# A change to a kernel

A Trainium2 kernel in Tile. Each change is traced through the code before it is run; then its result is given, and at the end why.

## The inputs

From the reference program:

~~~python
D_MODEL = 2048
BATCH = 1
SEQ = 256
DEPTH = 2
N_MIXERS = 2
N_RGLRU = (DEPTH + 1) // 2
N_RWKV = DEPTH // 2
D_FF = 4 * D_MODEL
D_RNN = D_MODEL
RG_HEADS = 8
RG_BLOCK = D_RNN // RG_HEADS
CONV_W = 4
RG_C = 8.0
RW_HEAD = 64
RW_HEADS = D_MODEL // RW_HEAD
DECAY_LORA = 96
AAA_LORA = 96
GATE_LORA = 256
RMS_EPS = 1e-6
GN_EPS = 64e-5
kernel_name = 'hybrid_rglru_rwkv7_sqrelu_trunk'
~~~

## The kernel

This version passes the check below. Parts that the changes do not touch are left out, as marked.

~~~python
import math
from contextlib import ExitStack
import numpy as np
import concourse.bass as bass
import concourse.tile as tile
from concourse import mybir
from concourse._compat import with_exitstack
F32 = mybir.dt.float32
F32R = mybir.dt.float32r
AF = mybir.ActivationFunctionType
ALU = mybir.AluOpType
PSUM = bass.MemoryType.PSUM
P = 128
D = 2048
NF = D // P
NP = NF // 2
S = 256
T = 64
NCH = S // T
DECAY = 0.5 * math.exp(-0.5)
RMS_EPS = 1e-6
GN_EPS = 64e-5
KK_EPS2 = 1e-24
VECS = [
    "g_mix0", "g_mlp0", "g_mix1", "g_mlp1", "g_fin",
    "cw0", "cw1", "cw2", "cw3", "cb", "gxb", "gab", "lam",
    "mu0", "mu1", "mu2", "mu3", "mu4", "mu5",
    "w0", "a0", "k_k", "k_a", "r_k", "ln_g", "ln_b",
]
DERIVED = ["hgx", "hga", "c", "nc", "hw0", "ha0", "kah", "kam", "nkk"]
TAP = None
def tap(nc, name, ap):
    if TAP is not None and name in TAP:
        nc.gpsimd.dma_start(out=TAP[name], in_=ap)
class Lanes:
    def __init__(self):
        self.lanes = {}
    def add(self, lane, gen):
        self.lanes.setdefault(lane, []).append(gen)
    def step(self, only=None):
        for lane in [only] if only else list(self.lanes):
            q = self.lanes.get(lane, [])
            while q:
                try:
                    next(q[0])
                    break
                except StopIteration:
                    q.pop(0)
    def drain(self, *lanes):
        while any(self.lanes.get(n) for n in lanes or self.lanes):
            for lane in lanes or list(self.lanes):
                self.step(lane)
@with_exitstack
def trunk(ctx: ExitStack, tc: tile.TileContext, A: dict, out: bass.AP):
    nc = tc.nc
    act, dve, pe = nc.scalar.activation, nc.vector, nc.tensor
    def pool(name, side="left"):
        return tc.tile_pool(name=name, bufs=1, side=side, reuse_waits="tile")
    cp = ctx.enter_context(tc.tile_pool(name="cp", bufs=1))
    wp = ctx.enter_context(tc.tile_pool(name="wp", bufs=1))
    pp = ctx.enter_context(tc.tile_pool(name="pp", bufs=2, space=PSUM))
    dp = ctx.enter_context(tc.tile_pool(name="dp", bufs=1, space=bass.MemoryType.DRAM))
    hs0 = ExitStack()
    hp = hs0.enter_context(pool("h0", "right"))
    h = [hp.tile([P, 4, S], F32, name=f"h_{q}") for q in range(4)]
    for q in range(4):
        nc.sync.dma_start(out=h[q], in_=A["x"][:, 4 * q : 4 * q + 4, :])
    V = cp.tile([P, len(VECS), NF], F32, name="V")
    nc.gpsimd.dma_start(out=V, in_=A["vecs"])
    K128 = cp.tile([P, 6, P], F32, name="K128")
    nc.gpsimd.dma_start(out=K128, in_=A["k128"])
    ident, center, ones_d, ones_h = (K128[:, i, :] for i in range(4))
    smask = K128[:, 4:6, :]
    cmask = cp.tile([P, S], F32, name="cmask")
    nc.gpsimd.dma_start(out=cmask, in_=A["cmask"])
    eps = cp.tile([P, 2], F32, name="eps")
    dve.memset(eps[:, 0:1], RMS_EPS)
    dve.memset(eps[:, 1:2], GN_EPS)
    heads2 = ones_h[:, 0 : 2 * T : T]
    def vec(name, f):
        i = VECS.index(name)
        return V[:, i, f : f + 1]
    Dv = cp.tile([P, len(DERIVED), NF], F32, name="Dv")
    def der(name, f=None):
        i = DERIVED.index(name)
        return Dv[:, i, :] if f is None else Dv[:, i, f : f + 1]
    def vall(name):
        return V[:, VECS.index(name), :]
    def derive():
        dve.tensor_scalar(der("hgx"), vall("gxb"), 0.5, None, op0=ALU.mult)
        dve.tensor_scalar(der("hga"), vall("gab"), 0.5, None, op0=ALU.mult)
        dve.tensor_scalar(der("hw0"), vall("w0"), 0.5, None, op0=ALU.mult)
        dve.tensor_scalar(der("ha0"), vall("a0"), 0.5, None, op0=ALU.mult)
        dve.tensor_scalar(der("kah"), vall("k_a"), 0.5, None, op0=ALU.mult)
        dve.tensor_scalar(der("kam"), vall("k_a"), -0.5, 1.0, op0=ALU.mult, op1=ALU.add)
        dve.tensor_scalar(der("nkk"), vall("k_k"), -0.5, None, op0=ALU.mult)
        lt = cp.tile([P, 5, NF], F32, name="lt")
        lam = vall("lam")
        dve.scalar_tensor_tensor(lt[:, 0], lam, -1.0, lam, op0=ALU.mult, op1=ALU.max)
        act(lt[:, 1], lt[:, 0], AF.Exp, scale=-1.0)
        dve.tensor_scalar(lt[:, 2], lt[:, 1], 2.0, None, op0=ALU.add)
        dve.reciprocal(out=lt[:, 3], in_=lt[:, 2])
        dve.tensor_tensor(out=lt[:, 1], in0=lt[:, 1], in1=lt[:, 3], op=ALU.mult)
        dve.tensor_tensor(out=lt[:, 2], in0=lt[:, 1], in1=lt[:, 1], op=ALU.mult)
        dve.memset(lt[:, 3], 1.0 / 19.0)
        for i in range(8, -1, -1):
            dve.tensor_tensor(out=lt[:, 3], in0=lt[:, 3], in1=lt[:, 2], op=ALU.mult)
            dve.tensor_scalar(lt[:, 3], lt[:, 3], 1.0 / (2 * i + 1), None, op0=ALU.add)
        dve.tensor_tensor(out=lt[:, 3], in0=lt[:, 3], in1=lt[:, 1], op=ALU.mult)
        dve.tensor_scalar(lt[:, 0], lam, 0.0, None, op0=ALU.min)
        dve.scalar_tensor_tensor(lt[:, 4], lt[:, 3], -2.0, lt[:, 0], op0=ALU.mult, op1=ALU.add)
        dve.tensor_scalar(der("c"), lt[:, 4], -4.0, None, op0=ALU.mult)
        dve.tensor_scalar(der("nc"), lt[:, 4], 4.0, None, op0=ALU.mult)
    lanes = Lanes()
    def split_w(src, cols, name):
        raw = wp.tile([P, cols], F32, tag="raw", bufs=3, name=f"raw_{name}")
        nc.sync.dma_start(out=raw, in_=src)
        hi = wp.tile([P, cols], F32R, tag="hi", bufs=2, name=f"hi_{name}")
        nc.scalar.copy(out=hi, in_=raw)
        lo = wp.tile([P, cols], F32R, tag="lo", bufs=2, name=f"lo_{name}")
        dve.tensor_tensor(out=lo, in0=raw, in1=hi.bitcast(F32), op=ALU.subtract)
        return hi, lo
    def split_x(hi, lo, src):
        nc.scalar.copy(out=hi, in_=src)
        dve.tensor_tensor(out=lo, in0=src, in1=hi.bitcast(F32), op=ALU.subtract)
    def mm3(ps, whi, wlo, xhl, start, stop):
        pe.matmul(ps, lhsT=whi, rhs=xhl[:, 0:S], start=start, stop=False)
        pe.matmul(ps, lhsT=whi, rhs=xhl[:, S : 2 * S], start=False, stop=False)
        pe.matmul(ps, lhsT=wlo, rhs=xhl[:, 0:S], start=False, stop=stop)
    def linear_steps(ps, wd, ops, name):
        n = len(ops)
        for ch in range(n // 8):
            hi, lo = split_w(wd[ch], 8 * P, f"{name}_{ch}")
            for k in range(8):
                i = ch * 8 + k
                mm3(ps, hi[:, k * P : (k + 1) * P], lo[:, k * P : (k + 1) * P], ops[i], i == 0, i == n - 1)
            yield
    def linear(wd, pairs, ops, name, evict, rate=1.0):
        due = 0.0
        for p in pairs:
            ps = pp.tile([P, 2, S], F32, tag="lin", name=f"ps_{name}_{p}")
            for j in range(2):
                for _ in linear_steps(ps[:, j, :], wd[2 * p + j], ops, f"{name}_{2 * p + j}"):
                    due += rate
                    while due >= 1.0:
                        lanes.step()
                        due -= 1.0
            evict(p, ps)
    def ops_of(tiles):
        return [t[:, j, :] for t in tiles for j in range(2)]
    def hpair(p):
        return h[p // 2][:, 2 * (p % 2) : 2 * (p % 2) + 2, :]
    class SumSq:
        def __init__(self, pool, name):
            self.pool, self.name, self.n = pool, name, 0
            self.acc = pool.tile([P, 2, S], F32, tag="ssacc", name=f"acc_{name}")
        def add(self, hp):
            if self.n == 0:
                act(self.acc, hp, AF.Square)
            else:
                sq = self.pool.tile([P, 2, S], F32, tag="sq", bufs=2, name=f"sq_{self.name}_{self.n}")
                act(sq, hp, AF.Square)
                dve.tensor_tensor(out=self.acc, in0=self.acc, in1=sq, op=ALU.add)
            self.n += 1
        def mean(self):
            ps = pp.tile([P, S], F32, tag="sm", name=f"ms_{self.name}")
            for j in range(2):
                pe.matmul(ps, lhsT=ones_d, rhs=self.acc[:, j, :], start=j == 0, stop=j == 1)
            return ps
    def rstd_of(ms, pool, name):
        r = pool.tile([P, S], F32, tag="rstd", name=f"rstd_{name}")
        act(r, ms, AF.Sqrt, bias=eps[:, 0:1])
        dve.reciprocal(out=r, in_=r)
        return r
    def bc2(x):
        return x.unsqueeze(1).to_broadcast([P, 2, S])
    def scaled_op(o, gname, p):
        for j in range(2):
            f = 2 * p + j
            act(o[:, j, 0:S], hpair(p)[:, j, :], AF.Copy, scale=vec(gname, f))
            dve.scalar_tensor_tensor(
                o[:, j, S:], hpair(p)[:, j, :], vec(gname, f), o[:, j, 0:S].bitcast(F32),
                op0=ALU.mult, op1=ALU.subtract,
            )
    with ExitStack() as st:
        op = st.enter_context(pool("rgo"))
        tp = st.enter_context(pool("rgt"))
        xt = [op.tile([P, 2, 2 * S], F32R, name=f"rgx_{p}") for p in range(NP)]
        yt = [op.tile([P, 2, 2 * S], F32R, name=f"rgy_{p}") for p in range(NP)]
        ss = SumSq(tp, "rg")
        for p in range(NP):
            scaled_op(xt[p], "g_mix0", p)
            ss.add(hpair(p))
        xops = ops_of(xt)
        rstd = rstd_of(ss.mean(), tp, "rg")
        derive()
        def t2(tag, hd, bufs=2):
            return tp.tile([P, 2, S], F32, tag=tag, bufs=bufs, name=f"{tag}_{hd}")
        gates = {}
        def lru(hd, rp):
            rc = t2("rc", hd)
# ... lines 202 to 210 left out
            ro = tp.tile([P, 2, 2 * S], F32R, tag="ro", bufs=2, name=f"ro_{hd}")
            split_x(ro[:, :, 0:S], ro[:, :, S:], rc)
            yield
            hi, lo = split_w(A["gxa"][hd], 2 * 2 * 2 * P, f"gxa_{hd}")
            psx = pp.tile([P, 4, S], F32, tag="big", name=f"psx_{hd}")
            for m in (2, 3, 0, 1):
                for k in range(2):
                    o = (m // 2) * 4 * P + k * 2 * P + (m % 2) * P
                    mm3(psx[:, m, :], hi[:, o : o + P], lo[:, o : o + P], ro[:, k, :], k == 0, k == 1)
            yield
            ti, tr, tl, aa = (t2(n, hd) for n in ("ti", "tr", "tl", "aa"))
# ... lines 222 to 240 left out
            dve.tensor_tensor(out=tr, in0=tr, in1=gates[hd], op=ALU.mult)
            yield
            split_x(yt[hd][:, :, 0:S], yt[hd][:, :, S:], tr)
        def rec_out(hd, ps):
            rp = tp.tile([P, 2, S + 4], F32, tag="rp", bufs=2, name=f"rp_{hd}")
            nc.gpsimd.memset(rp[:, :, 0:4], 0.0)
            dve.tensor_tensor(out=rp[:, :, 4:], in0=ps, in1=bc2(rstd), op=ALU.mult)
            lanes.add("lru", lru(hd, rp))
        def gate_out(hd, ps):
            gates[hd] = t2("gg", hd, 3)
            dve.tensor_tensor(out=gates[hd], in0=ps, in1=bc2(rstd), op=ALU.mult)
            act(gates[hd], gates[hd], AF.Gelu_apprx_tanh)
        for hd in range(NP):
            linear(A["w_in"][NF:], [hd], xops, "rec", rec_out)
            linear(A["w_in"], [hd], xops, "gate", gate_out)
        lanes.drain()
        def rg_out(p, ps):
            dve.tensor_tensor(out=hpair(p), in0=hpair(p), in1=ps, op=ALU.add)
        linear(A["rg_out"], range(NP), ops_of(yt), "rgout", rg_out)
    for q in range(4):
        tap(nc, f"h1_{q}", h[q])
    def mlp(i):
        with ExitStack() as st:
            op = st.enter_context(pool(f"mo{i}"))
            tp = st.enter_context(pool(f"mt{i}"))
            ss = SumSq(tp, f"mlp{i}")
            xt = []
            for p in range(NP):
                xt.append(op.tile([P, 2, 2 * S], F32R, name=f"mx{i}_{p}"))
                scaled_op(xt[p], f"g_mlp{i}", p)
                ss.add(hpair(p))
            xops = ops_of(xt)
            ms = ss.mean()
            r2 = tp.tile([P, S], F32, tag="r2", name=f"r2_{i}")
            dve.tensor_scalar(r2, ms, RMS_EPS, None, op0=ALU.add)
            dve.reciprocal(out=r2, in_=r2)
            for q in range(4):
                at = []
                def up_out(p, ps):
                    s = tp.tile([P, 2, S], F32, tag="s", bufs=2, name=f"s_{i}_{p}")
                    act(s, ps, AF.Relu)
                    dve.tensor_tensor(out=s, in0=s, in1=s, op=ALU.mult)
                    at.append(op.tile([P, 2, 2 * S], F32R, tag="ao", bufs=16, name=f"ao_{i}_{p}"))
                    split_x(at[-1][:, :, 0:S], at[-1][:, :, S:], s)
                def down_out(p, ps):
                    t = tp.tile([P, 2, S], F32, tag="t", bufs=2, name=f"t_{i}_{q}_{p}")
                    dve.tensor_tensor(out=t, in0=ps, in1=bc2(r2), op=ALU.mult)
                    dve.tensor_tensor(out=hpair(p), in0=hpair(p), in1=t, op=ALU.add)
                linear(A["up"][i], range(8 * q, 8 * q + 8), xops, f"up{i}", up_out)
                linear(A["down"][i][:, 2 * q : 2 * q + 2], range(NP), ops_of(at), f"dn{i}_{q}", down_out)
    mlp(0)
    for q in range(4):
        tap(nc, f"h2_{q}", h[q])
    hD = [dp.tile([P, 4, S], F32, name=f"hD_{q}") for q in range(4)]
    kD, vD, tD = ([dp.tile([P, 2, S], F32, name=f"{n}_{p}") for p in range(NP)] for n in ("kD", "vD", "tD"))
    scD, zrD, bkD, vtD = [], [], [], []
    for hf in range(2):
        scD.append(dp.tile([P, NCH, 8, 2, P], F32, name=f"scD_{hf}"))
        zrD.append(dp.tile([P, NCH, 8, P], F32, name=f"zrD_{hf}"))
        bkD.append(dp.tile([P, NCH - 1, 8, P], F32, name=f"bkD_{hf}"))
        vtD.append(dp.tile([S, 8, P], F32, name=f"vtD_{hf}"))
    rw = ExitStack()
    kp = rw.enter_context(pool("rwk"))
    hid = kp.tile([P, 4, 2 * S], F32R, name="hid")
    PT = [kp.tile([P, 8, NCH], F32, name=f"PT_{hf}") for hf in range(2)]
    SS = [kp.tile([P, 8, 2, 2], F32, name=f"SS_{hf}") for hf in range(2)]
    n_o, n_x, n_t = 12, 8, 11
    def ot(name, dt=F32R):
        return kp.tile([P, 2, 2 * S], dt, tag="o", bufs=n_o, name=name)
    def xt_(name, shape):
        return kp.tile(shape, F32, tag="x", bufs=n_x, name=name)
    def tt_(name, shape, dt=F32):
        return kp.tile(shape, dt, tag="t", bufs=n_t, name=name)
    nst = ExitStack()
    npool = nst.enter_context(pool("rwn"))
    ss = SumSq(npool, "rw")
    for p in range(NP):
        ss.add(hpair(p))
    for q in range(4):
        nc.gpsimd.dma_start(out=hD[q], in_=h[q])
    rstd = rstd_of(ss.mean(), npool, "rw")
    xn = [xt_(f"xn_{q}", [P, 4, S]) for q in range(4)]
    xx = [xt_(f"xx_{q}", [P, 4, S]) for q in range(4)]
    def shift(p):
        q, o = p // 2, 2 * (p % 2)
        n, x = xn[q][:, o : o + 2, :], xx[q][:, o : o + 2, :]
        for j in range(2):
            dve.scalar_tensor_tensor(
                n[:, j, :], hpair(p)[:, j, :], vec("g_mix1", 2 * p + j), rstd, op0=ALU.mult, op1=ALU.mult
            )
        dve.tensor_tensor(out=x[:, :, 1:], in0=n[:, :, : S - 1], in1=n[:, :, 1:], op=ALU.subtract)
        act(x[:, :, 0:1], n[:, :, 0:1], AF.Copy, scale=-1.0)
    def mix_pair(j, o, p, tpool, nb=2):
        xm = tpool.tile([P, 2, S], F32, tag="xm", bufs=nb, name=f"xm_{j}_{p}")
        for i in range(2):
            f = 2 * p + i
            dve.scalar_tensor_tensor(
                xm[:, i, :], xx[f // 4][:, f % 4, :], vec(f"mu{j}", f), xn[f // 4][:, f % 4, :],
                op0=ALU.mult, op1=ALU.add,
            )
        split_x(o[:, :, 0:S], o[:, :, S:], xm)
    kops = []
    for p in range(NP):
        shift(p)
        kops.append(ot(f"xk_{p}"))
        mix_pair(1, kops[p], p, npool)
    def k_out(p, ps):
        ks = npool.tile([P, 2, S], F32, tag="sq", bufs=2, name=f"ks0_{p}")
        nc.scalar.copy(out=ks, in_=ps)
        nc.gpsimd.dma_start(out=kD[p], in_=ks)
    def hidden(j, first, tiles, name):
        ts = []
        for p in range(NP):
            ts.append(tt_(f"x{name}_{p}", [P, 2, 2 * S], F32R))
            mix_pair(j, ts[p], p, npool)
            if p % 2:
                yield
        ps = pp.tile([P, 2, S], F32, tag="sm", name=f"ps_{name}")
        for i in range(tiles):
            yield from linear_steps(ps[:, i, :], A["lora1"][first + i], ops_of(ts), f"{name}_{i}")
        src = ps[:, 0:tiles, :]
        if name == "w1":
            t = npool.tile([P, 1, S], F32, tag="xm", bufs=2, name="t_w1")
            act(t, src, AF.Tanh)
            src = t
        elif name == "g1":
            t = npool.tile([P, 2, S], F32, tag="xm", bufs=2, name="t_g1")
            act(t, src, AF.Tanh, scale=0.5)
            dve.tensor_scalar(t, t, 0.5, 0.5, op0=ALU.mult, op1=ALU.add)
            src = t
        split_x(hid[:, first : first + tiles, 0:S], hid[:, first : first + tiles, S:], src)
    rops = []
    def mix_r():
        for p in range(NP):
            rops.append(ot(f"xr_{p}"))
            mix_pair(0, rops[p], p, npool)
            yield
    lanes.add("a", hidden(3, 0, 1, "w1"))
    lanes.add("a", hidden(4, 1, 1, "a1"))
    lanes.add("a", hidden(5, 2, 2, "g1"))
    lanes.add("a", mix_r())
    linear(A["rkv"][1], range(NP), ops_of(kops), "k", k_out, 0.9)
    lanes.drain()
    nst.close()
    hs0.close()
    pst = ExitStack()
    tp = pst.enter_context(pool("prep", "right"))
    vops = []
    def mix_v():
        for p in range(NP):
            vops.append(ot(f"xv_{p}"))
            mix_pair(2, vops[p], p, tp, 1)
            yield
    v4 = lambda t: t.rearrange("p (c t) -> p c t", t=T)
    v22 = lambda t: t.rearrange("p (c q t) -> p c q t", q=2, t=T)
    parts = lambda par: slice(64 * par, 64 * par + 64)
    def prep(p, rs):
        hf = p // 4
        lhi, llo = split_w(A["lora2"][p], 4 * P, f"lora2_{p}")
        ks = tp.tile([P, 2, S], F32, tag="ks", bufs=2, name=f"ks_{p}")
        nc.gpsimd.dma_start(out=ks, in_=kD[p])
        ZR = tt_(f"ZR_{p}", [P, 2, NCH, 2, T])
        BKT = tt_(f"BKT_{p}", [P, NCH - 1, 2, P])
        for j in range(2):
# ... lines 405 to 407 left out
            sq = tp.tile([P, S], F32, tag="ksq", name=f"ksq_{f}")
            act(sq, ks[:, j, :], AF.Square, scale=vec("k_k", f))
            pu = pp.tile([P, 2, S], F32, tag="sm", name=f"pu_{f}")
# ... lines 411 to 413 left out
            thw = tp.tile([P, S], F32, tag="thw", bufs=2, name=f"thw_{f}")
            tha = tp.tile([P, S], F32, tag="tha", bufs=2, name=f"tha_{f}")
# ... lines 416 to 418 left out
            pn = pp.tile([P, 2, 2], F32, tag="sm", name=f"pn_{f}")
# ... lines 420 to 424 left out
            Pd = tp.tile([P, NCH, T + 1], F32, tag="Pd", bufs=2, name=f"Pd_{f}")
            Pi = tp.tile([P, S], F32, tag="Pi", bufs=2, name=f"Pi_{f}")
# ... lines 427 to 430 left out
            kk = tp.tile([P, S], F32, tag="kk", bufs=1, name=f"kk_{f}")
# ... lines 432 to 437 left out
            BK = tp.tile([P, 2, 4, T], F32, tag="BK", bufs=2, name=f"BK_{f}")
            dve.scalar_tensor_tensor(BK[:, :, 1:3, :], v22(kk), der("nkk", f), v22(Pi), op0=ALU.mult, op1=ALU.mult)
# ... lines 440 to 446 left out
            sc = pp.tile([P, 2, NCH, P], F32, tag="big", name=f"sc_{f}")
            for c in range(NCH):
                for e in range(2):
                    pe.matmul(sc[:, e, c, :], lhsT=bk[parts(e), c, :], rhs=zs[parts(e), c, :], start=True, stop=True)
            yield
            SC = tt_(f"SC_{f}", [P, NCH, 2, P])
            for e in range(2):
                dve.tensor_tensor(
                    out=SC[:, :, e, :].rearrange("p (c q) s -> p c q s", q=2),
                    in0=sc[:, e].rearrange("p (c q) s -> p c q s", q=2),
                    in1=smask.unsqueeze(1).to_broadcast([P, 2, 2, P]), op=ALU.mult,
                )
            nc.gpsimd.dma_start(out=scD[hf][:, :, f8], in_=SC)
            pt = pp.tile([P, NCH - 1, P], F32, tag="sm", name=f"pt_{f}")
# ... lines 461 to 470 left out
    prepared = set()
    def r_out(p, ps):
        while p >= 2 and p - 2 not in prepared:
            lanes.step()
        rs = tp.tile([P, 2, S], F32, tag="rs", bufs=2, name=f"rs_{p}")
        nc.scalar.copy(out=rs, in_=ps)
        lanes.add("prep", prep(p, rs))
        if p % 4 == 3:
            lanes.add("prep", diagonal(p // 4))
        if p == 3:
            lanes.add("prep", inverse(0))
    Xs, XTs = {}, {}
    def diagonal(hf):
        rho = SS[hf].rearrange("p f e c -> p (f e c)")
        dve.reciprocal(out=rho, in_=rho)
        AD = tt_(f"AD_{hf}", [P, 32, 32])
        A01 = tt_(f"A01_{hf}", [P, 32, 32])
        for qd in range(4):
            bh, d = qd // 2, qd % 2
            q = slice(32 * qd, 32 * qd + 32)
            zo = 64 * bh + 32 * d
            for dst, o in ((AD, zo), (A01, zo + 32))[: 2 - d]:
                for c in range(2):
                    nc.gpsimd.dma_start(
                        out=dst[q].rearrange("p (g c) s -> p g c s", c=2)[:, :, c, :],
                        in_=scD[hf][q, 2 * c + 1 - bh, :, :, o : o + 32].rearrange("p f e s -> p (f e) s"),
                    )
        rN = kp.tile([P, 32], F32, tag="rN", name=f"rN_{hf}")
        dve.transpose(rN, rho)
        M = tt_(f"M_{hf}", [P, 32, 32])
        dve.transpose(M, AD.rearrange("p n t -> p t n"))
        dve.tensor_tensor(out=M, in0=M, in1=rN.unsqueeze(2).to_broadcast([P, 32, 32]), op=ALU.mult)
        X = tt_(f"X_{hf}", [P, 32, 32])
        nc.gpsimd.memset(X, 0.0)
        nc.gpsimd.memset(X.rearrange("p a b -> p (a b)")[:, 0::33], 1.0)
        yield
        for j in range(31):
            tm = kp.tile([P, 256], F32, tag="tm", bufs=2, name=f"tm_{hf}_{j}")
            a, b = 31 - j, j + 1
            tv = tm[:, : a * b].rearrange("p (a b) -> p a b", b=b)
            dve.tensor_tensor(
                out=tv, in0=M[:, j + 1 :, j : j + 1].to_broadcast([P, a, b]),
                in1=X[:, j : j + 1, : j + 1].to_broadcast([P, a, b]), op=ALU.mult,
            )
            dve.tensor_tensor(out=X[:, j + 1 :, : j + 1], in0=X[:, j + 1 :, : j + 1], in1=tv, op=ALU.add)
            if j % 2:
                yield
        Xs[hf] = X, A01, rho
    def inverse(hf):
        while hf not in Xs:
            yield
        X, A01, rho = Xs[hf]
        XT = kp.tile([P, 32, T], F32, tag="XT", name=f"XT_{hf}")
        nc.gpsimd.memset(XT, 0.0)
        for qd in range(4):
            q, d = slice(32 * qd, 32 * qd + 32), qd % 2
            dve.transpose(XT[q, :, 32 * d : 32 * d + 32].rearrange("p n i -> p i n"), X[q])
            if qd == 1:
                yield
        XR = tt_(f"XR_{hf}", [P, 32, 32])
        dve.transpose(XR.rearrange("p n l -> p l n"), X.rearrange("p i l -> p l i"))
        yield
        Q = tt_(f"Q_{hf}", [P, 32, 32])
        for bh in range(2):
            q0, q1 = slice(64 * bh, 64 * bh + 32), slice(64 * bh + 32, 64 * bh + 64)
            pq = pp.tile([P, 32, 32], F32, tag="big", name=f"pq_{hf}_{bh}")
            for n in range(32):
                pe.matmul(pq[q1, n, :], lhsT=A01[q0, n, :], rhs=XR[q0, n, :], start=True, stop=True)
            dve.tensor_tensor(
                out=Q[q1], in0=pq[q1], in1=rho[q1].unsqueeze(2).to_broadcast([32, 32, 32]), op=ALU.mult
            )
            yield
            px = pp.tile([P, 32, 32], F32, tag="big", name=f"px_{hf}_{bh}")
            for n in range(32):
                pe.matmul(px[q0, n, :], lhsT=Q[q1, n, :], rhs=XT[q1, n, 32:64], start=True, stop=True)
            nc.scalar.copy(out=XT[q0, :, 32:64], in_=px[q0])
            yield
        XTs[hf] = XT
    lanes.add("mix", mix_v())
    linear(A["rkv"][0], range(NP), ops_of(rops), "r", r_out, 2.5)
    lanes.drain("mix")
    def v_out(p, ps):
        hf, f8 = p // 4, 2 * (p % 4)
        vs = tp.tile([P, 2, S], F32, tag="vs", bufs=2, name=f"vs_{p}")
        nc.scalar.copy(out=vs, in_=ps)
        nc.gpsimd.dma_start(out=vD[p], in_=vs)
        pc = pp.tile([P, 2, 2, P], F32, tag="sm", name=f"pc_{p}")
        for j in range(2):
            for i in range(2):
                pe.matmul(pc[:, i, j, :], lhsT=vs[:, j, i * P : (i + 1) * P], rhs=center, start=True, stop=True)
        vt = tp.tile([P, 2, 2, P], F32, tag="vs", bufs=2, name=f"vt_{p}")
        nc.scalar.copy(out=vt, in_=pc)
        nc.gpsimd.dma_start(
            out=vtD[hf].rearrange("(i t) f c -> t i f c", i=2)[:, :, f8 : f8 + 2, :], in_=vt
        )
    Ys = {}
    def core(hf):
        XT, rho = XTs[hf], SS[hf].rearrange("p f e c -> p (f e) c")
        St = kp.tile([P, 8, T], F32, tag="St", name=f"St_{hf}")
        Sb = tt_(f"Sb_{hf}", [P, 8, P])
        nc.gpsimd.memset(Sb, 0.0)
        for c in range(NCH):
# ... lines 573 to 575 left out
            SC = []
# ... lines 577 to 579 left out
            VU = xt_(f"VU_{hf}_{c}", [P, 8, P])
            nc.gpsimd.dma_start(out=VU[pk], in_=vtD[hf][c * T : (c + 1) * T])
            if c > 0:
                ZR = xt_(f"ZRc_{hf}_{c}", [P, 8, P])
                nc.gpsimd.dma_start(out=ZR, in_=zrD[hf][:, c])
            if c < NCH - 1:
                BKT = xt_(f"BKc_{hf}_{c}", [P, 8, P])
# ... lines 587 to 590 left out
            pw = pp.tile([P, 8, P], F32, tag="big", name=f"pw_{hf}_{c}")
            Ws = tt_(f"Ws_{hf}_{c}", [P, 8, P])
            pu = pp.tile([P, 8, P], F32, tag="big", name=f"pU_{hf}_{c}")
# ... lines 594 to 622 left out
            if c < NCH - 1:
                pS = pp.tile([P, 8, T], F32, tag="sm", name=f"pS_{hf}_{c}")
# ... lines 625 to 647 left out
    def output(hf, tp, tags):
        for cc in range(2):
            Y = Ys[hf, cc]
            sq = tt_(f"ysq_{hf}_{cc}", [P, 16, T])
            act(sq, Y.rearrange("p f (e i) -> p (f e) i", e=2), AF.Square)
            gs = kp.tile([P, 16], F32, tag="gs", bufs=2, name=f"gs_{hf}_{cc}")
# ... lines 654 to 659 left out
        for i in range(4):
            p = 4 * hf + i
            tl = tp.tile([P, 2, S], F32, tag=tags[0], bufs=2, name=f"tl_{p}")
            nc.gpsimd.dma_start(out=tl, in_=tD[p])
            vl = tp.tile([P, 2, S], F32, tag=tags[1], bufs=2, name=f"vl_{p}")
            nc.gpsimd.dma_start(out=vl, in_=vD[p])
            ghi, glo = split_w(A["g2"][p], 4 * P, f"g2_{p}")
            pn = pp.tile([P, 2, S], F32, tag="sm", name=f"pyt_{p}")
            pb = pp.tile([P, 4, S], F32, tag="big", name=f"pbo_{p}")
# ... lines 669 to 677 left out
            yv = tp.tile([P, 2, S], F32, tag=tags[2], bufs=tags[3], name=f"yv_{p}")
# ... lines 679 to 689 left out
    while 0 not in XTs:
# ... lines 691 to 699 left out
    h = [hp.tile([P, 4, S], F32, name=f"h2_{q}") for q in range(4)]
    for q in range(4):
        nc.gpsimd.dma_start(out=h[q], in_=hD[q])
    def w_out(p, ps):
        dve.tensor_tensor(out=hpair(p), in0=hpair(p), in1=ps, op=ALU.add)
# ... lines 705 to 710 left out
    linear(A["rw_out"][:, 1:2], range(NP), ops_of([yt[p] for p in range(4, 8)]), "rwo1", w_out)
    ost.close()
    rw.close()
    for q in range(4):
        tap(nc, f"h3_{q}", h[q])
    mlp(1)
    for q in range(4):
        tap(nc, f"h4_{q}", h[q])
    with ExitStack() as st:
        tp = st.enter_context(pool("fin"))
        ss = SumSq(tp, "fin")
        for p in range(NP):
            ss.add(hpair(p))
        rstd = rstd_of(ss.mean(), tp, "fin")
        for q in range(4):
            for j in range(4):
                dve.scalar_tensor_tensor(
                    h[q][:, j, :], h[q][:, j, :], vec("g_fin", 4 * q + j), rstd, op0=ALU.mult, op1=ALU.mult
                )
            nc.sync.dma_start(out=out[:, 4 * q : 4 * q + 4, :], in_=h[q])
    hs1.close()
def layout(a):
    c = np.ascontiguousarray
    def chunks(w):
        k, n = w.shape
        return c(w.reshape(k // 1024, 8, P, n // P, P).transpose(3, 0, 2, 1, 4)).reshape(n // P, k // 1024, P, 8 * P)
    def pad_cols(w):
        return np.pad(w, ((0, 0), (0, P - w.shape[1])))
    def pad_rows(w):
        return np.pad(w, ((0, P - w.shape[0]), (0, 0)))
    f32 = np.float32
    o = {}
    o["x"] = c(a["x"][0].T.reshape(NF, P, S).transpose(1, 0, 2))
    rows = [
        a["norm_mix_g"][0], a["norm_mlp_g"][0], a["norm_mix_g"][1], a["norm_mlp_g"][1], a["final_norm_g"],
        *a["rg_conv_w"][0], a["rg_conv_b"][0], a["rg_gx_b"][0], a["rg_ga_b"][0], a["rg_lambda"][0],
        *a["rw_mu"][0], a["rw_w0"][0], a["rw_a0"][0], a["rw_k_k"][0], a["rw_k_a"][0],
        a["rw_r_k"][0].reshape(D), a["rw_ln_g"][0], a["rw_ln_b"][0],
    ]
    o["vecs"] = c(np.stack(rows).reshape(len(rows), NF, P).transpose(2, 0, 1))
    o["w_in"] = chunks(a["rg_w_in"][0])
    gxa = np.stack([a["rg_gx_w"][0], a["rg_ga_w"][0]], 1)
    o["gxa"] = c(gxa.reshape(8, 2, 2, P, 2 * P).transpose(0, 3, 1, 2, 4)).reshape(8, P, 8 * P)
    o["rg_out"] = chunks(a["rg_w_out"][0])
    for i in range(2):
        o[f"up{i}"] = chunks(a["w_mlp_up"][i])
        o[f"down{i}"] = chunks(a["w_mlp_down"][i])
    for i in range(3):
        o[f"rkv{i}"] = chunks(a["rw_w_rkv"][0, i])
    o["lora1"] = chunks(np.concatenate([pad_cols(a["rw_w1"][0]), pad_cols(a["rw_a1"][0]), a["rw_g1"][0]], 1))
    wa = np.stack([pad_rows(a["rw_w2"][0]), pad_rows(a["rw_a2"][0])])
    o["lora2"] = c(wa.reshape(2, P, NP, 2, P).transpose(2, 1, 3, 0, 4)).reshape(NP, P, 4 * P)
    o["g2"] = c(a["rw_g2"][0].reshape(2, P, NP, 2, P).transpose(2, 1, 3, 0, 4)).reshape(NP, P, 4 * P)
    o["rw_out"] = chunks(a["rw_w_out"][0])
    i = np.arange(P)
    eye = np.eye(P, dtype=f32)
    head = (i[:, None] // T == i[None, :] // T).astype(f32)
    s, t = i[:, None] % T, i[None, :] % T
    smask = [np.where((i[None, :] < T) == (q == 0), s <= t, s < t) for q in range(2)]
    o["k128"] = c(np.stack([eye, eye - head / T, np.full((P, P), 1.0 / D, f32), head, *smask], 1).astype(f32))
    o["cmask"] = np.tile((np.arange(S) % T != 0).astype(f32), (P, 1))
    return o
def build(arrays):
    import concourse.bacc as _bacc
    nc = _bacc.Bacc("TRN2", target_bir_lowering=False, num_devices=1)
    A = {
        n: nc.dram_tensor(f"in_{n}", v.shape, mybir.dt.from_np(v.dtype), kind="ExternalInput").ap()
        for n, v in arrays.items()
    }
    A["up"], A["down"] = ([A[f"{n}{i}"] for i in range(2)] for n in ("up", "down"))
    A["rkv"] = [A[f"rkv{i}"] for i in range(3)]
    out = nc.dram_tensor("out", (P, NF, S), F32, kind="ExternalOutput").ap()
    return nc, A, out
def kernel(**inputs):
    from concourse.bass_utils import run_bass_kernel_spmd as _run
    arrays = layout({n: np.asarray(v) for n, v in inputs.items()})
    nc, A, out = build(arrays)
    with tile.TileContext(nc) as tc:
        trunk(tc, A, out)
    r = _run(nc, [{f"in_{n}": v for n, v in arrays.items()}], core_ids=[0])
    got = r.results[0]["out"]
    return np.ascontiguousarray(got.transpose(2, 1, 0)).reshape(1, S, D)
~~~

## The check

Each version is built for the chip and then run in the instruction-level simulator with its race detector on. The run must end, and the outputs must be finite and agree with the reference within bounds. A version can fail by a data race, a semaphore race, a deadlock, NaN or inf, wrong values, a read of memory that it has not written, or a refusal by the build. The simulator fills memory that was never written with NaN and refuses most reads of bytes that still belong to an earlier tile. Tile gives a tile its slot at its first write; tiles of one tag take their slots in the order in which the code first writes them, while other ready work may be reordered; a deadlock over slots is found when the kernel is built. The race detector takes semaphore waits and drains, with what follows from them, as order. Queue order serves between TensorE's matmuls and transposes, except in the row-tile case below; on another engine it does not order a compute instruction's write after an earlier compute instruction's read, whatever the distance. It also counts as data races, when nothing orders them, two engines on one PSUM bank and 32-partition quadrant, reads included; two matmuls from different row tiles of one tiling mode into one bank and quadrant; and two Pool instructions in which different Q7 cores both read or both write the same 16 partitions, the cores being counted from each operand's start partition. A wait on an engine's compute instruction covers its earlier compute instructions. Most reads of SBUF or PSUM bytes last written under another tensor's name are refused, padding included.

## Change 1, to the kernel above

~~~diff
--- before.py
+++ after.py
@@ -27,7 +27,7 @@
     "mu0", "mu1", "mu2", "mu3", "mu4", "mu5",
     "w0", "a0", "k_k", "k_a", "r_k", "ln_g", "ln_b",
 ]
-DERIVED = ["hgx", "hga", "c", "nc", "hw0", "ha0", "kah", "kam", "nkk"]
+DERIVED = ["hgx", "hga", "c", "nc", "hw0", "ha0", "kah", "kam", "nkk", *(f"om{j}" for j in range(6))]
 TAP = None
 def tap(nc, name, ap):
     if TAP is not None and name in TAP:
@@ -94,6 +94,8 @@
         dve.tensor_scalar(der("kah"), vall("k_a"), 0.5, None, op0=ALU.mult)
         dve.tensor_scalar(der("kam"), vall("k_a"), -0.5, 1.0, op0=ALU.mult, op1=ALU.add)
         dve.tensor_scalar(der("nkk"), vall("k_k"), -0.5, None, op0=ALU.mult)
+        i, j = VECS.index("mu0"), DERIVED.index("om0")
+        dve.tensor_scalar(Dv[:, j : j + 6], V[:, i : i + 6], -1.0, 1.0, op0=ALU.mult, op1=ALU.add)
         lt = cp.tile([P, 5, NF], F32, name="lt")
         lam = vall("lam")
         dve.scalar_tensor_tensor(lt[:, 0], lam, -1.0, lam, op0=ALU.mult, op1=ALU.max)
@@ -112,39 +114,75 @@
         dve.tensor_scalar(der("c"), lt[:, 4], -4.0, None, op0=ALU.mult)
         dve.tensor_scalar(der("nc"), lt[:, 4], 4.0, None, op0=ALU.mult)
     lanes = Lanes()
-    def split_w(src, cols, name):
-        raw = wp.tile([P, cols], F32, tag="raw", bufs=3, name=f"raw_{name}")
+    def split_into(hi, lo, raw, src):
         nc.sync.dma_start(out=raw, in_=src)
-        hi = wp.tile([P, cols], F32R, tag="hi", bufs=2, name=f"hi_{name}")
-        nc.scalar.copy(out=hi, in_=raw)
-        lo = wp.tile([P, cols], F32R, tag="lo", bufs=2, name=f"lo_{name}")
-        dve.tensor_tensor(out=lo, in0=raw, in1=hi.bitcast(F32), op=ALU.subtract)
-        return hi, lo
+        split_x(hi, lo, raw)
+    plan, ready = [], []
+    AHEAD = 2
+    def plan_linear(wd, fs, wide=0):
+        chs = [wd[f] for f in fs]
+        n = chs[0].shape[0]
+        plan.extend(chs[i][c] for c in range(n) for i in range(wide))
+        plan.extend(ch[c] for ch in chs[wide:] for c in range(n))
+    pos = {"split": 0, "used": 0}
+    def next_chunk():
+        i = pos["used"]
+        pos["used"] += 1
+        while pos["split"] < min(i + 1 + AHEAD, len(plan)):
+            n = pos["split"]
+            raw = wp.tile([P, 8 * P], F32, tag="raw", bufs=3, name=f"raw_{n}")
+            hi = wp.tile([P, 8 * P], F32R, tag="hi", bufs=AHEAD + 1, name=f"hi_{n}")
+            lo = wp.tile([P, 8 * P], F32R, tag="lo", bufs=AHEAD + 1, name=f"lo_{n}")
+            split_into(hi, lo, raw, plan[n])
+            ready.append((hi, lo))
+            pos["split"] += 1
+        return ready[i]
     def split_x(hi, lo, src):
         nc.scalar.copy(out=hi, in_=src)
         dve.tensor_tensor(out=lo, in0=src, in1=hi.bitcast(F32), op=ALU.subtract)
-    def mm3(ps, whi, wlo, xhl, start, stop):
-        pe.matmul(ps, lhsT=whi, rhs=xhl[:, 0:S], start=start, stop=False)
-        pe.matmul(ps, lhsT=whi, rhs=xhl[:, S : 2 * S], start=False, stop=False)
-        pe.matmul(ps, lhsT=wlo, rhs=xhl[:, 0:S], start=False, stop=stop)
-    def linear_steps(ps, wd, ops, name):
+    def mm3(ps, whi, wlo, xhl, start, stop, **kw):
+        pe.matmul(ps, lhsT=whi, rhs=xhl[:, 0:S], start=start, stop=False, **kw)
+        pe.matmul(ps, lhsT=whi, rhs=xhl[:, S : 2 * S], start=False, stop=False, **kw)
+        pe.matmul(ps, lhsT=wlo, rhs=xhl[:, 0:S], start=False, stop=stop, **kw)
+    def linear(wd, pairs, ops, name, evict, rate=1.0, wide=False):
         n = len(ops)
-        for ch in range(n // 8):
-            hi, lo = split_w(wd[ch], 8 * P, f"{name}_{ch}")
-            for k in range(8):
-                i = ch * 8 + k
-                mm3(ps, hi[:, k * P : (k + 1) * P], lo[:, k * P : (k + 1) * P], ops[i], i == 0, i == n - 1)
-            yield
-    def linear(wd, pairs, ops, name, evict, rate=1.0):
         due = 0.0
+        pairs = list(pairs)
+        def between():
+            nonlocal due
+            due += rate
+            while due >= 1.0:
+                lanes.step()
+                due -= 1.0
+        def psum(p):
+            return pp.tile([P, 2, S], F32, tag="lin", name=f"ps_{name}_{p}")
+        tiles = {}
+        if wide:
+            tiles = {p: psum(p) for p in pairs[:2]}
+            for c in range(n // 8):
+                chunks = [next_chunk() for _ in range(3)]
+                for k in range(8):
+                    i = c * 8 + k
+                    o = slice(k * P, (k + 1) * P)
+                    for m, (hi, lo) in enumerate(chunks):
+                        mm3(
+                            tiles[pairs[m // 2]][:, m % 2, :], hi[:, o], lo[:, o], ops[i],
+                            i == 0 and m % 2 == 0, i == n - 1, skip_group_check=True,
+                        )
+                for _ in range(3):
+                    between()
         for p in pairs:
-            ps = pp.tile([P, 2, S], F32, tag="lin", name=f"ps_{name}_{p}")
+            ps = tiles.get(p) or psum(p)
             for j in range(2):
-                for _ in linear_steps(ps[:, j, :], wd[2 * p + j], ops, f"{name}_{2 * p + j}"):
-                    due += rate
-                    while due >= 1.0:
-                        lanes.step()
-                        due -= 1.0
+                if wide and 2 * pairs.index(p) + j < 3:
+                    continue
+                for c in range(n // 8):
+                    hi, lo = next_chunk()
+                    for k in range(8):
+                        i = c * 8 + k
+                        o = slice(k * P, (k + 1) * P)
+                        mm3(ps[:, j, :], hi[:, o], lo[:, o], ops[i], i == 0, i == n - 1)
+                    between()
             evict(p, ps)
     def ops_of(tiles):
         return [t[:, j, :] for t in tiles for j in range(2)]
@@ -167,6 +205,10 @@
             for j in range(2):
                 pe.matmul(ps, lhsT=ones_d, rhs=self.acc[:, j, :], start=j == 0, stop=j == 1)
             return ps
+    def sumsq_lane(ss):
+        for p in range(NP):
+            ss.add(hpair(p))
+            yield
     def rstd_of(ms, pool, name):
         r = pool.tile([P, S], F32, tag="rstd", name=f"rstd_{name}")
         act(r, ms, AF.Sqrt, bias=eps[:, 0:1])
@@ -182,6 +224,23 @@
                 o[:, j, S:], hpair(p)[:, j, :], vec(gname, f), o[:, j, 0:S].bitcast(F32),
                 op0=ALU.mult, op1=ALU.subtract,
             )
+    win = A["w_in"]
+    rg_order = [("rec", 0)] + [x for i in range(7) for x in (("rec", i + 1), ("gate", i))] + [("gate", 7)]
+    for kind, hd in rg_order:
+        f0 = 2 * hd + (NF if kind == "rec" else 0)
+        plan_linear(win, (f0, f0 + 1))
+    plan_linear(A["rg_out"], range(NF))
+    def plan_mlp(i):
+        for q in range(4):
+            plan_linear(A["up"][i], range(16 * q, 16 * q + 16))
+            plan_linear(A["down"][i][:, 2 * q : 2 * q + 2], range(NF))
+    plan_mlp(0)
+    plan_linear(A["rkv"][1], range(NF), 3)
+    plan_linear(A["rkv"][0], range(NF))
+    plan_linear(A["rkv"][2], range(NF))
+    for i in range(2):
+        plan_linear(A["rw_out"][:, i : i + 1], range(NF))
+    plan_mlp(1)
     with ExitStack() as st:
         op = st.enter_context(pool("rgo"))
         tp = st.enter_context(pool("rgt"))
@@ -190,8 +249,9 @@
         ss = SumSq(tp, "rg")
         for p in range(NP):
             scaled_op(xt[p], "g_mix0", p)
+        xops = ops_of(xt)
+        for p in range(NP):
             ss.add(hpair(p))
-        xops = ops_of(xt)
         rstd = rstd_of(ss.mean(), tp, "rg")
         derive()
         def t2(tag, hd, bufs=2):
@@ -211,7 +271,9 @@
             ro = tp.tile([P, 2, 2 * S], F32R, tag="ro", bufs=2, name=f"ro_{hd}")
             split_x(ro[:, :, 0:S], ro[:, :, S:], rc)
             yield
-            hi, lo = split_w(A["gxa"][hd], 2 * 2 * 2 * P, f"gxa_{hd}")
+            raw = tp.tile([P, 8 * P], F32, tag="graw", name=f"graw_{hd}")
+            hi, lo = (tp.tile([P, 8 * P], F32R, tag=n, name=f"{n}_{hd}") for n in ("ghi", "glo"))
+            split_into(hi, lo, raw, A["gxa"][hd])
             psx = pp.tile([P, 4, S], F32, tag="big", name=f"psx_{hd}")
             for m in (2, 3, 0, 1):
                 for k in range(2):
@@ -238,6 +300,8 @@
             yield
             for j in range(2):
                 dve.tensor_tensor_scan(tr[:, j, :], aa[:, j, :], ti[:, j, :], 0.0, op0=ALU.mult, op1=ALU.add)
+            while hd not in gates:
+                yield
             dve.tensor_tensor(out=tr, in0=tr, in1=gates[hd], op=ALU.mult)
             yield
             split_x(yt[hd][:, :, 0:S], yt[hd][:, :, S:], tr)
@@ -250,16 +314,15 @@
             gates[hd] = t2("gg", hd, 3)
             dve.tensor_tensor(out=gates[hd], in0=ps, in1=bc2(rstd), op=ALU.mult)
             act(gates[hd], gates[hd], AF.Gelu_apprx_tanh)
-        for hd in range(NP):
-            linear(A["w_in"][NF:], [hd], xops, "rec", rec_out)
-            linear(A["w_in"], [hd], xops, "gate", gate_out)
+        for kind, hd in rg_order:
+            linear(None, [hd], xops, kind, rec_out if kind == "rec" else gate_out, 1.2)
         lanes.drain()
         def rg_out(p, ps):
             dve.tensor_tensor(out=hpair(p), in0=hpair(p), in1=ps, op=ALU.add)
         linear(A["rg_out"], range(NP), ops_of(yt), "rgout", rg_out)
     for q in range(4):
         tap(nc, f"h1_{q}", h[q])
-    def mlp(i):
+    def mlp(i, done=None):
         with ExitStack() as st:
             op = st.enter_context(pool(f"mo{i}"))
             tp = st.enter_context(pool(f"mt{i}"))
@@ -268,12 +331,13 @@
             for p in range(NP):
                 xt.append(op.tile([P, 2, 2 * S], F32R, name=f"mx{i}_{p}"))
                 scaled_op(xt[p], f"g_mlp{i}", p)
-                ss.add(hpair(p))
             xops = ops_of(xt)
-            ms = ss.mean()
             r2 = tp.tile([P, S], F32, tag="r2", name=f"r2_{i}")
-            dve.tensor_scalar(r2, ms, RMS_EPS, None, op0=ALU.add)
-            dve.reciprocal(out=r2, in_=r2)
+            def scale():
+                yield from sumsq_lane(ss)
+                dve.tensor_scalar(r2, ss.mean(), RMS_EPS, None, op0=ALU.add)
+                dve.reciprocal(out=r2, in_=r2)
+            lanes.add("ss", scale())
             for q in range(4):
                 at = []
                 def up_out(p, ps):
@@ -286,6 +350,8 @@
                     t = tp.tile([P, 2, S], F32, tag="t", bufs=2, name=f"t_{i}_{q}_{p}")
                     dve.tensor_tensor(out=t, in0=ps, in1=bc2(r2), op=ALU.mult)
                     dve.tensor_tensor(out=hpair(p), in0=hpair(p), in1=t, op=ALU.add)
+                    if done and q == 3:
+                        done(p)
                 linear(A["up"][i], range(8 * q, 8 * q + 8), xops, f"up{i}", up_out)
                 linear(A["down"][i][:, 2 * q : 2 * q + 2], range(NP), ops_of(at), f"dn{i}_{q}", down_out)
     mlp(0)
@@ -304,44 +370,47 @@
     hid = kp.tile([P, 4, 2 * S], F32R, name="hid")
     PT = [kp.tile([P, 8, NCH], F32, name=f"PT_{hf}") for hf in range(2)]
     SS = [kp.tile([P, 8, 2, 2], F32, name=f"SS_{hf}") for hf in range(2)]
-    n_o, n_x, n_t = 12, 8, 11
+    n_o, n_x, n_t = 12, 8, 9
     def ot(name, dt=F32R):
         return kp.tile([P, 2, 2 * S], dt, tag="o", bufs=n_o, name=name)
     def xt_(name, shape):
         return kp.tile(shape, F32, tag="x", bufs=n_x, name=name)
     def tt_(name, shape, dt=F32):
         return kp.tile(shape, dt, tag="t", bufs=n_t, name=name)
+    def small_w(src, name):
+        raw = xt_(f"raw_{name}", [P, 4 * P])
+        hl = tt_(f"hl_{name}", [P, 2, 4 * P], F32R)
+        split_into(hl[:, 0, :], hl[:, 1, :], raw, src)
+        return hl[:, 0, :], hl[:, 1, :]
     nst = ExitStack()
     npool = nst.enter_context(pool("rwn"))
     ss = SumSq(npool, "rw")
+    xn = [xt_(f"xn_{q}", [P, 4, S]) for q in range(4)]
     for p in range(NP):
         ss.add(hpair(p))
+        for j in range(2):
+            f = 2 * p + j
+            act(xn[f // 4][:, f % 4, :], h[f // 4][:, f % 4, :], AF.Copy, scale=vec("g_mix1", f))
+    rstd = rstd_of(ss.mean(), npool, "rw")
     for q in range(4):
         nc.gpsimd.dma_start(out=hD[q], in_=h[q])
-    rstd = rstd_of(ss.mean(), npool, "rw")
-    xn = [xt_(f"xn_{q}", [P, 4, S]) for q in range(4)]
-    xx = [xt_(f"xx_{q}", [P, 4, S]) for q in range(4)]
-    def shift(p):
+    def normed(p):
         q, o = p // 2, 2 * (p % 2)
-        n, x = xn[q][:, o : o + 2, :], xx[q][:, o : o + 2, :]
-        for j in range(2):
-            dve.scalar_tensor_tensor(
-                n[:, j, :], hpair(p)[:, j, :], vec("g_mix1", 2 * p + j), rstd, op0=ALU.mult, op1=ALU.mult
-            )
-        dve.tensor_tensor(out=x[:, :, 1:], in0=n[:, :, : S - 1], in1=n[:, :, 1:], op=ALU.subtract)
-        act(x[:, :, 0:1], n[:, :, 0:1], AF.Copy, scale=-1.0)
-    def mix_pair(j, o, p, tpool, nb=2):
-        xm = tpool.tile([P, 2, S], F32, tag="xm", bufs=nb, name=f"xm_{j}_{p}")
+        n = xn[q][:, o : o + 2, :]
+        dve.tensor_tensor(out=n, in0=n, in1=bc2(rstd), op=ALU.mult)
+    def mix_pair(j, o, p, tpool, tag="xm", nb=2):
+        xm = tpool.tile([P, 2, S], F32, tag=tag, bufs=nb, name=f"xm_{j}_{p}")
         for i in range(2):
             f = 2 * p + i
+            x = xn[f // 4][:, f % 4, :]
+            act(xm[:, i, :], x, AF.Copy, scale=der(f"om{j}", f))
             dve.scalar_tensor_tensor(
-                xm[:, i, :], xx[f // 4][:, f % 4, :], vec(f"mu{j}", f), xn[f // 4][:, f % 4, :],
-                op0=ALU.mult, op1=ALU.add,
+                xm[:, i, 1:], x[:, : S - 1], vec(f"mu{j}", f), xm[:, i, 1:], op0=ALU.mult, op1=ALU.add
             )
         split_x(o[:, :, 0:S], o[:, :, S:], xm)
     kops = []
     for p in range(NP):
-        shift(p)
+        normed(p)
         kops.append(ot(f"xk_{p}"))
         mix_pair(1, kops[p], p, npool)
     def k_out(p, ps):
@@ -356,8 +425,18 @@
             if p % 2:
                 yield
         ps = pp.tile([P, 2, S], F32, tag="sm", name=f"ps_{name}")
+        ops = ops_of(ts)
         for i in range(tiles):
-            yield from linear_steps(ps[:, i, :], A["lora1"][first + i], ops_of(ts), f"{name}_{i}")
+            for c in range(2):
+                raw, hi, lo = (
+                    kp.tile([P, 8 * P], F32R if n != "raw" else F32, tag="x", bufs=n_x, name=f"{n}_{name}_{i}_{c}")
+                    for n in ("raw", "hi", "lo")
+                )
+                split_into(hi, lo, raw, A["lora1"][first + i][c])
+                for k in range(8):
+                    o = slice(k * P, (k + 1) * P)
+                    mm3(ps[:, i, :], hi[:, o], lo[:, o], ops[8 * c + k], c + k == 0, c + k == 8)
+                yield
         src = ps[:, 0:tiles, :]
         if name == "w1":
             t = npool.tile([P, 1, S], F32, tag="xm", bufs=2, name="t_w1")
@@ -379,7 +458,7 @@
     lanes.add("a", hidden(4, 1, 1, "a1"))
     lanes.add("a", hidden(5, 2, 2, "g1"))
     lanes.add("a", mix_r())
-    linear(A["rkv"][1], range(NP), ops_of(kops), "k", k_out, 0.9)
+    linear(A["rkv"][1], range(NP), ops_of(kops), "k", k_out, 1.0, wide=True)
     lanes.drain()
     nst.close()
     hs0.close()
@@ -389,14 +468,14 @@
     def mix_v():
         for p in range(NP):
             vops.append(ot(f"xv_{p}"))
-            mix_pair(2, vops[p], p, tp, 1)
+            mix_pair(2, vops[p], p, tp, nb=1)
             yield
     v4 = lambda t: t.rearrange("p (c t) -> p c t", t=T)
     v22 = lambda t: t.rearrange("p (c q t) -> p c q t", q=2, t=T)
     parts = lambda par: slice(64 * par, 64 * par + 64)
     def prep(p, rs):
         hf = p // 4
-        lhi, llo = split_w(A["lora2"][p], 4 * P, f"lora2_{p}")
+        lhi, llo = small_w(A["lora2"][p], f"lora2_{p}")
         ks = tp.tile([P, 2, S], F32, tag="ks", bufs=2, name=f"ks_{p}")
         nc.gpsimd.dma_start(out=ks, in_=kD[p])
         ZR = tt_(f"ZR_{p}", [P, 2, NCH, 2, T])
@@ -449,7 +528,7 @@
                 for e in range(2):
                     pe.matmul(sc[:, e, c, :], lhsT=bk[parts(e), c, :], rhs=zs[parts(e), c, :], start=True, stop=True)
             yield
-            SC = tt_(f"SC_{f}", [P, NCH, 2, P])
+            SC = xt_(f"SC_{f}", [P, NCH, 2, P])
             for e in range(2):
                 dve.tensor_tensor(
                     out=SC[:, :, e, :].rearrange("p (c q) s -> p c q s", q=2),
@@ -476,11 +555,13 @@
         nc.scalar.copy(out=rs, in_=ps)
         lanes.add("prep", prep(p, rs))
         if p % 4 == 3:
-            lanes.add("prep", diagonal(p // 4))
+            lanes.add("diag", diagonal(p // 4))
         if p == 3:
-            lanes.add("prep", inverse(0))
+            lanes.add("diag", inverse(0))
     Xs, XTs = {}, {}
     def diagonal(hf):
+        while 4 * hf + 3 not in prepared:
+            yield
         rho = SS[hf].rearrange("p f e c -> p (f e c)")
         dve.reciprocal(out=rho, in_=rho)
         AD = tt_(f"AD_{hf}", [P, 32, 32])
@@ -551,14 +632,14 @@
     lanes.drain("mix")
     def v_out(p, ps):
         hf, f8 = p // 4, 2 * (p % 4)
-        vs = tp.tile([P, 2, S], F32, tag="vs", bufs=2, name=f"vs_{p}")
+        vs = tp.tile([P, 2, S], F32, tag="rs", bufs=2, name=f"vs_{p}")
         nc.scalar.copy(out=vs, in_=ps)
         nc.gpsimd.dma_start(out=vD[p], in_=vs)
         pc = pp.tile([P, 2, 2, P], F32, tag="sm", name=f"pc_{p}")
         for j in range(2):
             for i in range(2):
                 pe.matmul(pc[:, i, j, :], lhsT=vs[:, j, i * P : (i + 1) * P], rhs=center, start=True, stop=True)
-        vt = tp.tile([P, 2, 2, P], F32, tag="vs", bufs=2, name=f"vt_{p}")
+        vt = tp.tile([P, 2, 2, P], F32, tag="vs", bufs=1, name=f"vt_{p}")
         nc.scalar.copy(out=vt, in_=pc)
         nc.gpsimd.dma_start(
             out=vtD[hf].rearrange("(i t) f c -> t i f c", i=2)[:, :, f8 : f8 + 2, :], in_=vt
@@ -663,7 +744,7 @@
             nc.gpsimd.dma_start(out=tl, in_=tD[p])
             vl = tp.tile([P, 2, S], F32, tag=tags[1], bufs=2, name=f"vl_{p}")
             nc.gpsimd.dma_start(out=vl, in_=vD[p])
-            ghi, glo = split_w(A["g2"][p], 4 * P, f"g2_{p}")
+            ghi, glo = small_w(A["g2"][p], f"g2_{p}")
             pn = pp.tile([P, 2, S], F32, tag="sm", name=f"pyt_{p}")
             pb = pp.tile([P, 4, S], F32, tag="big", name=f"pbo_{p}")
             for j in range(2):
@@ -713,21 +794,51 @@
     rw.close()
     for q in range(4):
         tap(nc, f"h3_{q}", h[q])
-    mlp(1)
-    for q in range(4):
-        tap(nc, f"h4_{q}", h[q])
-    with ExitStack() as st:
-        tp = st.enter_context(pool("fin"))
-        ss = SumSq(tp, "fin")
-        for p in range(NP):
-            ss.add(hpair(p))
-        rstd = rstd_of(ss.mean(), tp, "fin")
-        for q in range(4):
-            for j in range(4):
-                dve.scalar_tensor_tensor(
-                    h[q][:, j, :], h[q][:, j, :], vec("g_fin", 4 * q + j), rstd, op0=ALU.mult, op1=ALU.mult
-                )
-            nc.sync.dma_start(out=out[:, 4 * q : 4 * q + 4, :], in_=h[q])
+    fst = ExitStack()
+    fp = fst.enter_context(pool("fin", "right"))
+    fss = SumSq(fp, "fin")
+    turned, hgs = {}, {}
+    def turn(p):
+        tag = ("big", "big", "big", "big", "sm", "sm", "lin", "lin")[p]
+        if tag == "big" and p % 2:
+            turned[p] = turned[p - 1]
+        else:
+            turned[p] = pp.tile([P, 2 if tag == "big" else 1, 2, 2 * P], F32, tag=tag, name=f"turn_{p}")
+        turned[p, "at"] = turned[p][:, p % 2 if tag == "big" else 0]
+        for j in range(2):
+            for i in range(2):
+                o = slice(i * P, (i + 1) * P)
+                pe.transpose(turned[p, "at"][:, i, j * P : (j + 1) * P], hgs[p][:, j, o], ident)
+    def done(p):
+        fss.add(hpair(p))
+        hgs[p] = fp.tile([P, 2, S], F32, tag="hg", bufs=2, name=f"hg_{p}")
+        for j in range(2):
+            act(hgs[p][:, j, :], hpair(p)[:, j, :], AF.Copy, scale=vec("g_fin", 2 * p + j))
+        if p < NP - 1:
+            turn(p)
+    mlp(1, done)
+    ms = pp.tile([P, 2], F32, tag="lin", name="ms_fin")
+    for i in range(2):
+        for j in range(2):
+            pe.matmul(
+                ms[:, i : i + 1], lhsT=fss.acc[:, j, i * P : (i + 1) * P], rhs=ones_d[:, 0:1], start=j == 0, stop=j == 1
+            )
+    rf = fp.tile([P, 2], F32, name="rf")
+    act(rf, ms, AF.Sqrt, bias=eps[:, 0:1])
+    dve.reciprocal(out=rf, in_=rf)
+    turn(NP - 1)
+    res = fp.tile([P, 2, D], F32, name="res")
+    for p in range(NP):
+        for i in range(2):
+            o = res[:, i, 2 * P * p : 2 * P * (p + 1)]
+            if i == 0:
+                act(o, turned[p, "at"][:, i, :], AF.Copy, scale=rf[:, i : i + 1])
+            else:
+                dve.tensor_scalar(o, turned[p, "at"][:, i, :], rf[:, i : i + 1], None, op0=ALU.mult)
+        if p % 2:
+            q = slice(4 * P * (p // 2), 4 * P * (p // 2 + 1))
+            nc.sync.dma_start(out=out.rearrange("(i t) d -> t i d", i=2)[:, :, q], in_=res[:, :, q])
+    fst.close()
     hs1.close()
 def layout(a):
     c = np.ascontiguousarray
@@ -779,7 +890,7 @@
     }
     A["up"], A["down"] = ([A[f"{n}{i}"] for i in range(2)] for n in ("up", "down"))
     A["rkv"] = [A[f"rkv{i}"] for i in range(3)]
-    out = nc.dram_tensor("out", (P, NF, S), F32, kind="ExternalOutput").ap()
+    out = nc.dram_tensor("out", (S, D), F32, kind="ExternalOutput").ap()
     return nc, A, out
 def kernel(**inputs):
     from concourse.bass_utils import run_bass_kernel_spmd as _run
@@ -789,4 +900,4 @@
         trunk(tc, A, out)
     r = _run(nc, [{f"in_{n}": v for n, v in arrays.items()}], core_ids=[0])
     got = r.results[0]["out"]
-    return np.ascontiguousarray(got.transpose(2, 1, 0)).reshape(1, S, D)
+    return got.reshape(1, S, D)
~~~

### Trace

1. The hunks, in order.
 - `DERIVED` gains om0..om5; `derive` fills them.
 - `split_w` goes; `split_into`, `plan`, `next_chunk` come, with tags raw/hi/lo at 3 buffers each. `mm3` takes keywords. `linear` reads planned chunks and gains `wide`.
 - `sumsq_lane` and the plan calls are added.
 - RG: sums of squares come after the scaled ops. `gxa` gets its own tags graw/ghi/glo. `lru` waits for `gates`. Rec and gate are reordered, at rate 1.2.
 - MLP: r2 is computed in lane "ss"; a `done` hook is added.
 - RWKV: `n_t` goes 11→9, `xx` is dropped, the mixing formula changes, `small_w` is added, LoRA chunks use tag x, and the k product is wide.
 - prep: SC moves to tag x, `diagonal` and `inverse(0)` move to lane "diag", vs uses tag rs, and vt has one buffer.
 - Tail: transposes into PSUM tags big/sm/lin, tile `res`, and `out` becomes (S, D).

2. The om rows. `Dv[:, j : j + 6] = V[:, i : i + 6] * -1 + 1`, and mu0..mu5 are adjacent in `VECS` just as om0..om5 are in `DERIVED`. Old mixing: xn + mu·(prev − xn). New: `act(... scale=der(om))` writes all 256 columns, then columns 1: add mu·x[:, :S-1]. Column 0 becomes (1−mu)·x, equal to the old xx[0] = −x. The in-place second input sits at the same addresses as the output, so there is no shifted overlap. Algebra closes.

3. Does the plan order equal the consumption order? RG: each `rg_order` entry plans f0, f0+1 with two chunks each; `linear(None,[hd])` consumes j=0,1 with n//8 = 16//8 = 2. Equal. `rg_out`: 16×2. Up, q=0: f 0..15; pairs 0..7 give f=2p+j. Down: each `wd[f]` of the slice has shape[0]=2, and `at` gives 16 ops. Wide k: the plan holds c0:(0,1,2), c1:(0,1,2), then f3 c0, c1; the code draws three per c, then pair 1 with j=1. Equal. `rw_out` slices have one chunk and 8 ops. The printed "rwo1" call is the last before `mlp(1)`. The order of calls inside the omitted lines is not visible.

4. Chunk slots. Ordinary trip i=5: splits reach 7; chunk 7 needs the slot of chunk 4, whose matmuls were already emitted. Wide, first chunk number b: three `next_chunk` calls come first, so splits reach b+4 before the matmuls of b are emitted. Is that a deadlock over 3 slots? hi_{b+3} waits for the release of b. Those matmuls need b, b+1, b+2, the kops and two lin tiles, none depending on b+3. Tag order keeps b+3 after b+2, and ready matmuls may go ahead of blocked copies. The next trip, b+3..b+5, repeats this. No cycle.

5. Wide PSUM flags. Each lin tile is [P,2,256] fp32, one bank. At i=0: m=0 starts and clears the bank; m=1 has start False, its columns' bits are clear, so it overwrites, as the Trainium skill's PSUM page states for a second group in disjoint columns. m=2 starts the second bank. Later pair 1, j=1 starts again and clears bits, but j=0 is complete there and its data remain. Pair 0 is skipped for both j and evicted whole. `2 * pairs.index(p) + j < 3` yields 0,1,2. Numerically closed.

6. RG. `lru(0)` may reach `while hd not in gates` during rec 1 or gate 0; it yields, and gate 0's evict fills the dictionary. For hd=7, gate 7 is last and evicts before `lanes.drain()`. Could rec's rp (2 buffers) block? The readers of rp precede the gate wait in `lru` and do not need the gate. graw/ghi/glo are single, but the lane runs one head at a time. Added space is 12 KiB in rgt plus 8 KiB in wp; xt, yt, h, wp and cp come to about 124 KiB, and the printed rgt tags to near 57 KiB, so room remains.

7. MLP r2. `scale()` needs 9 steps (8 yields, then mean and reciprocal). The first up `linear` gives 32 at rate 1, before the first `down_out` reads r2 or changes h. Sums therefore see the old h.

8. RWKV slots. Tag x: 4 xn plus raw, hi, lo is 7 of 8; the next chunk reuses released ones. Tag t: 8 mixed tiles of 9, with the lane serial. wp grows 8 KiB, kp shrinks 8 KiB, Dv grows 384 bytes, and prep loses 2 KiB of vs.

9. Interleaved "diag". `diagonal(0)` waits for 3 in `prepared`; `lanes.step()` in `r_out` steps every lane, so the wait can be met. prep now holds hl, ZR, BKT in t (SC left), while the diagonal holds AD, A01, M, X: 7 of 9. Inverse holds A01, X, XR, Q, about the same. Is core with `diagonal(1)` above 9? core's SC, Y and other tiles are partly left out; the total cannot be formed. The body of `while 0 not in XTs:` and output's tag names are also left out, so a step limited to "prep", or a "vs" tag asked for with bufs=2, cannot be excluded.

10. Tail PSUM. `turn`: p 0,1 share a big tile (a bank each), 2,3 the other; 4,5 take both sm; 6 takes lin. Tag lin order: psum 5, psum 6, turn 6, psum 7, ms_fin, turn 7. turn 6 uses psum 5's slot, psum 7 uses 6's, ms_fin follows psum 7's eviction, and turn 7 follows the Sqrt that reads ms. Each step releases what the next needs. Nothing else asks for sm or big there.

11. Tail values. The transpose of hg gives [t, d] at column j·128+d; `res[:, i, 256p:256p+256]` is d=(2p+j)·128+d. `ms[:, i]` sums acc over the partitions with 1/2048 over j=0,1; the start for i=1 clears bits only, after i=0 is complete. rf is 1/sqrt(ms+eps), per token. Odd p sends 512 columns covering p−1 and p. The (S, D) result needs only the final reshape. ACT reads column block i=0 and VectorE i=1 of the same bank; Tile serializes two engines on one bank.

12. Tail space: cp 7072 + wp 36864 + h 16384 + mo 98304 + mt 15360 + fin about 26.7 KB = about 200.6 KB, against about 212,800 bytes. Over 12 KB remain.

13. Weighing: no printed line produces a failure. The riskiest new access is the wide product's split ahead of its matmuls with three slots; it closes because `mm3` uses only chunks already held. What remains open is slot pressure in the omitted core under `n_t = 9`, a possible deadlock rather than a shown one. The forecast is that the version passes.

Verdict before the run: it passes the check (chance of passing: 66 in 100).

### Result

The version passed the check.

## Why change 1 passed

A near version deadlocked:

~~~text
DeadlockException: Deadlock detected!
Tile ms_fin_27329 (needed by I-27330, InstMatmult from kernel.py::822) is waiting for a slot of tag 'lin' of pool 'pp' (bufs=2); all of that tag's slots are held by turn_6_27199, turn_7_27322.
If the tiles on a line above must be live at the same time, raise bufs= for their tag or give some of them another tag.
  line 897, in kernel: with tile.TileContext(nc) as tc:
~~~

From that version to this one (the hunks that bear on the fault; one other is left out):

~~~diff
--- before.py
+++ after.py
@@ -798,23 +798,24 @@
     fp = fst.enter_context(pool("fin", "right"))
     fss = SumSq(fp, "fin")
-    turned = {}
+    turned, hgs = {}, {}
     def turn(p):
-        fss.add(hpair(p))
-        hg = fp.tile([P, 2, S], F32, tag="hg", bufs=2, name=f"hg_{p}")
-        for j in range(2):
-            act(hg[:, j, :], hpair(p)[:, j, :], AF.Copy, scale=vec("g_fin", 2 * p + j))
         tag = ("big", "big", "big", "big", "sm", "sm", "lin", "lin")[p]
         if tag == "big" and p % 2:
-            ps = turned[p - 1][1]
+            turned[p] = turned[p - 1]
         else:
-            ps = pp.tile([P, 2 if tag == "big" else 1, 2, 2 * P], F32, tag=tag, name=f"turn_{p}")
-        ps = ps, ps
-        turned[p] = ps
-        t = ps[0][:, p % 2 if tag == "big" else 0]
+            turned[p] = pp.tile([P, 2 if tag == "big" else 1, 2, 2 * P], F32, tag=tag, name=f"turn_{p}")
+        turned[p, "at"] = turned[p][:, p % 2 if tag == "big" else 0]
         for j in range(2):
             for i in range(2):
-                pe.transpose(t[:, i, j * P : (j + 1) * P], hg[:, j, i * P : (i + 1) * P], ident)
-        turned[p] = (t, ps[0])
-    mlp(1, turn)
+                o = slice(i * P, (i + 1) * P)
+                pe.transpose(turned[p, "at"][:, i, j * P : (j + 1) * P], hgs[p][:, j, o], ident)
+    def done(p):
+        fss.add(hpair(p))
+        hgs[p] = fp.tile([P, 2, S], F32, tag="hg", bufs=2, name=f"hg_{p}")
+        for j in range(2):
+            act(hgs[p][:, j, :], hpair(p)[:, j, :], AF.Copy, scale=vec("g_fin", 2 * p + j))
+        if p < NP - 1:
+            turn(p)
+    mlp(1, done)
     ms = pp.tile([P, 2], F32, tag="lin", name="ms_fin")
     for i in range(2):
@@ -826,4 +827,5 @@
     act(rf, ms, AF.Sqrt, bias=eps[:, 0:1])
     dve.reciprocal(out=rf, in_=rf)
+    turn(NP - 1)
     res = fp.tile([P, 2, D], F32, name="res")
     for p in range(NP):
~~~

The place most likely to break was the tail's use of tag `lin`, which has two slots. In the near version `turn` ran whole for all eight pairs inside `mlp(1, turn)`, so `turn_6` and `turn_7` were both written before `ms_fin`. Both stay live until the final scaling reads them, and that scaling needs `rf`, which needs `ms_fin`. The message says exactly this: `ms_fin` waits for a slot of `lin` while `turn_6` and `turn_7` hold both.

Here `if p < NP - 1: turn(p)` keeps the last transpose out of `done`, and `turn(NP - 1)` stands after `dve.reciprocal(out=rf, in_=rf)`. First writes of `lin` then run: down pair 6, `turn_6`, down pair 7, `ms_fin`, `turn_7`. `ms_fin` takes the slot that pair 7's eviction frees, and `turn_7` takes `ms_fin`'s slot once `act(rf, ms, AF.Sqrt, ...)` has read it. Only `turn_6` and one other tile are ever held together.

Splitting `done` from `turn` also keeps `fss.add(hpair(p))` and the `hgs[7]` copy before the sum, so `ms_fin` still covers all eight pairs. The deciding rule is that slots are taken at first write in code order, as the check's text says, and kept until the tile's last use; the message shows `turn_6` and `turn_7` still holding theirs.

On a chip. No chip run of this version is shown, and a pass in the simulator leaves that open.

The trace in hindsight. Step 10 decided it: its order "turn 6, psum 7, ms_fin, turn 7" is the one that frees a slot each time. Its opening "psum 5, psum 6, turn 6" is right too: pair 6's eviction comes before `done(6)`.

Step 13 nevertheless named the wide product's early splits as the riskiest access; the near version broke at the `lin` tiles instead, which step 10 had closed.

Steps 3 and 9 rested on left-out lines. The pass settles, for the simulator, the doubts about `n_t = 9` in core, the omitted lane steps and output's tags.

To carry over. When long-lived PSUM tiles borrow a tag, list that tag's first writes in code order and check that a tile needed to release them does not come after they fill every slot.
